# A change to a kernel

A Trainium2 kernel in raw Bass. Each change is traced through the code before it is run; then its result is given, and at the end why.

## The inputs

From the reference program:

~~~python
D_MODEL = 1024
BATCH = 1
SEQ = 256
DEPTH = 1
CHUNK = 64
N_ATTN_HEADS = 8
HEAD_DIM = 64
ATTN_WIDTH = N_ATTN_HEADS * HEAD_DIM
CONV_GROUPS = 8
CONV_WIDTH_CH = 512
CONV_K = 3
Q_BLOCK = 128
FFN_HIDDEN = int(math.ceil(8 * D_MODEL / 3 / 256) * 256)
RMS_EPS = 1e-6
_COLS = [ATTN_WIDTH, ATTN_WIDTH, ATTN_WIDTH, N_ATTN_HEADS,
         CONV_WIDTH_CH, CONV_WIDTH_CH, CONV_WIDTH_CH,
         D_MODEL, D_MODEL]
IN_COLS = sum(_COLS)
_SPLITS = list(np.cumsum(_COLS)[:-1])
DEPTH_2 = 2
N_MIXERS = 2
N_HEADS = 8
HEAD_DIM_2 = D_MODEL // N_HEADS
DIFF_HALF = HEAD_DIM_2 // 2
MOBA_BLOCK = 256
MOBA_TOPK = 3
D_FF = -(-8 * D_MODEL // (3 * 256)) * 256
N_BUCKETS = 32
MAX_EXACT = N_BUCKETS // 2
MAX_DISTANCE = 2048
N_MOBA_LAYERS = (DEPTH_2 + 1) // 2
N_DIFF_LAYERS = DEPTH_2 // 2
NEG_INF = -1e30
_drawn_inputs = setup_inputs
def setup_inputs(seed=0):
    out = dict(first_inputs(seed))
    for name, value in second_inputs(seed + 1).items():
        if name != "x":
            out[name + "_2"] = value
    return out
def setup_inputs(seed=0):
    import zlib
    import numpy as np
    out = dict(_drawn_inputs(seed))
    spreads = {}
    factors = {'ada_b_2': 3.645}
    for name, (base, spread) in spreads.items():
        noise = np.random.default_rng([zlib.crc32(name.encode()), seed]).standard_normal(out[name].shape)
        drawn = base * np.exp(spread * noise) if base else spread * noise
        out[name] = __import__('jax').numpy.asarray(drawn.astype(out[name].dtype))
    for name, factor in factors.items():
        out[name] = (out[name] * factor).astype(out[name].dtype)
    return out
~~~

## The kernel

This version passes the check below. Parts that the changes do not touch are left out, as marked.

~~~python
import math
from contextlib import ExitStack
import concourse.bass as bass
from concourse import mybir
F32 = mybir.dt.float32
F32R = mybir.dt.float32r
ALU = mybir.AluOpType
ACT = mybir.ActivationFunctionType
AX_X = mybir.AxisListType.X
P = 128
S = 256
NT = S // P
D = 1024
KC = D // P
H = 8
HD1 = 64
AW = H * HD1
AC = AW // P
HD2 = D // H
DIFF = HD2 // 2
FF = -(-8 * D // (3 * 256)) * 256
FG = FF // 256
BUCKETS = 32
EPS = 1e-6
NEG = -1e30
LAMBDA_INIT = 0.8 - 0.6 * math.exp(-0.3 * 1)
SLAB = 2048
# ... lines 28 to 34 stand in the diff
MOD_GAIN = {(layer, part, what): N_MOD + KC * (4 * layer + 2 * part + (what == 2))
            for layer in range(2) for part in range(2) for what in (1, 2)}
IDENT, FLIP, TRI, ONES = 0, P, 2 * P, 3 * P
MASK = ONES + P
N_CONST = MASK + S
BIAS_W = 3 * P
GAIN_SLOT = {"mix": 0, "ffn": 1, (0, 0): 2, (0, 1): 0, (1, 0): 1, (1, 1): 2}
W0, W1 = slice(0, P), slice(P, 3 * P)
# ... lines 43 to 67 left out
def load_order():
# ... lines 69 to 71 left out
    after = {}
    for b, (lo, hi) in enumerate(plan):
        for k in range(KC):
            at = lo + k * (hi - lo) // (KC - 1) if b else (4 + k if k < 2 else 14 + 2 * (k - 2))
# ... lines 76 to 80 left out
STREAM = load_order()
SLOT = {m: i % N_RAW for i, (kind, m) in enumerate(STREAM) if kind == "main"}
def moving_order(blocks):
    first = [(0, i, c) for i, cs in enumerate(blocks) for c in cs]
# ... lines 85 to 87 left out
        self.sem, self.count, self.at = sem, 0, {}
    def up(self, *keys, by=1):
        self.count += by
        for key in keys:
            assert key not in self.at, key
            self.at[key] = self.count
        return self.sem, by
class Lane:
    def __init__(self, engine):
        self.engine, self.passed, self.next, self.slabs = engine, {}, 0, 0
    def wait_ge(self, signal, *keys):
        for key in keys:
            while key not in signal.at:
                yield
            value = signal.at[key]
            if self.passed.get(id(signal), 0) < value:
                self.passed[id(signal)] = value
                self.engine.wait_ge(signal.sem, value)
    def items(self, n):
        while self.slabs <= n and self.next < len(STREAM):
            i, (kind, m) = self.next, STREAM[self.next]
            self.next += 1
            self.slabs += kind == "main"
            yield i, kind, m
# ... lines 112 to 118 left out
def build_program(nc, dram, out):
    with ExitStack() as ctx:
        def sb(name, shape, dt=F32):
            return ctx.enter_context(nc.sbuf_tensor(name, shape, dt))
        signals = []
        def sig(name):
            signals.append(Signal(ctx.enter_context(nc.semaphore(name))))
            return signals[-1]
        with ExitStack() as arriving:
            raw = [arriving.enter_context(nc.sbuf_tensor(f"raw{i}", [P, SLAB], F32)) for i in range(N_RAW)]
        low = [sb(f"low{i}", [P, SLAB], F32R) for i in range(N_RAW)]
        high = [sb(f"high{i}", [P, SLAB], F32R) for i in range(N_HI)]
        x_res = sb("x_res", [P, NT, D])
        h_hi = sb("h_hi", [P, KC, S], F32R)
        h_lo = sb("h_lo", [P, KC, S], F32R)
# ... lines 134 to 136 left out
        work_v = sb("work_v", [P, NT, D])
        bias = sb("bias", [P, H, S])
        gain = [sb(f"gain{i}", [P, D]) for i in range(3)]
# ... lines 140 to 144 left out
        prob_t = [sb(f"prob_t{i}", [P, 3 * P]) for i in range(2)]
        const = sb("const", [P, N_CONST])
        cols = sb("cols", [P, N_COLUMNS])
        mod_cols = sb("mod_cols", [P, 8, KC])
        stat = sb("stat", [P, 32])
# ... lines 150 to 153 left out
        wf_raw = sb("wf_raw", [P, KC * H])
# ... lines 155 to 160 left out
        ident_r = sb("ident_r", [H, H], F32R)
        diff_stat = sb("diff_stat", [P, NT * H])
        minus_half = sb("minus_half", [P, NT * H])
        psum = [ctx.enter_context(nc.psum_tensor(f"psum{i}", [P, 512], F32)) for i in range(8)]
# ... lines 165 to 173 stand in the diff
        gain_in = [sig(f"gain_in{i}") for i in range(3)]
        stored = sig("stored")
        rounded, squared, affined, evacuated, hi_made, exped, probs_copied, small_act = (sig(n) for n in (
            "rounded", "squared", "affined", "evacuated", "hi_made", "exped", "probs_copied", "small_act"))
        rest, summed, modulated, joined, scaled, h_hi_made, h_lo_made, gained, x_made, produced, lo_made = (sig(n) for n in (
            "rest", "summed", "modulated", "joined", "scaled", "h_hi_made", "h_lo_made", "gained", "x_made", "produced", "lo_made"))
        squared_dve = sig("squared_dve")
# ... lines 181 to 187 stand in the diff
        flip = const[:, FLIP:FLIP + P]
        tri = const[:, TRI:ONES + P]
        mask = const[:, MASK:MASK + S]
        work_a = work[:, 0:NT * D]
        work_b = work[:, NT * D:].rearrange("p (k n) -> p k n", k=KC)
        heads = work[:, :].rearrange("p (h n) -> p h n", h=H)
        qT = work_b[:, 0:AC, :]
        kT = work_b[:, AC:2 * AC, :]
# ... lines 196 to 202 left out
        def col(name, a=0, n=None):
            o, w = COLUMNS[name]
            return cols[:, o + a:o + a + (w if n is None else n)]
        def half_of(t, c):
            return slice((2 * t + c) * 512, (2 * t + c + 1) * 512)
        def tile_of(t):
            return slice(t * P, (t + 1) * P)
        def pair(i):
            return psum[i][:, :].rearrange("p (k n) -> p k n", k=2)
        bank_of = {}
        owner = {i: [] for i in range(8)}
        turn = [0]
        def bank(key, *freed, at=None):
            if at is None:
                at = turn[0] % 4
                turn[0] += 1
            for signal, done in owner[at]:
                yield from pe.wait_ge(signal, done)
            owner[at] = list(freed)
# ... lines 222 to 229 stand in the diff
            at = 4 * layer + 2 * part
            return mod_cols[:, at, :], mod_cols[:, at + 1, :], [(modulated, (layer, part, 0)), (modulated, (layer, part, 1))]
        GROUPS = [[(0, 4), (4, 8)], [(0, 2), (2, 6), (6, 8)]]
        PIECES = [[[(0, 2), (2, 4)], [(4, 8)]], [[(0, 1), (1, 2)], [(2, 4), (4, 6)], [(6, 8)]]]
        ALL_PIECES = [[p for g in PIECES[t] for p in g] for t in range(NT)]
        def pe_turn(stage, t):
            for g, (a, b) in enumerate(GROUPS[t]):
# ... lines 237 to 243 stand in the diff
        def act_affine(stage, t, g):
            scale, shift, given = columns_of(stage)
            a, b = GROUPS[t][g]
            yield from act.wait_ge(turned, (stage, t, g))
            for signal, key in given:
                yield from act.wait_ge(signal, key)
            for k in range(a, b):
                o, to = psum[bank_of[stage, t, g]][:, (k - a) * P:(k - a + 1) * P], work_b[:, k, tile_of(t)]
                if shift is None:
                    m = nc.scalar.activation(to, o, ACT.Copy, scale=scale[:, k:k + 1])
# ... lines 254 to 266 stand in the diff
                *h_lo_made.up(*((stage, t, k) for k in range(a, b))))
        def act_square(src, key, t, c, base):
            nc.scalar.activation(work_v[:, t, c * 512:(c + 1) * 512], src, ACT.Square, scale=D ** -0.5,
# ... lines 270 to 276 stand in the diff
            yield from pool.wait_ge(signal, key)
            yield from pool.wait_ge(small_pool, "halves")
            nc.gpsimd.tensor_tensor(sums, sums, minus_half[:, 0:n], ALU.pow).then_inc(*powed.up(key))
        def dve_scale_x(stage, t):
            yield from dve.wait_ge(powed, ("x", stage, t))
            for c in range(2):
                nc.vector.tensor_scalar(work_a[:, half_of(t, c)], x_res[:, t, c * 512:(c + 1) * 512],
                                        stat[:, 2 * t:2 * t + 1], None, ALU.mult).then_inc(*scaled.up((stage, t, c)))
        POST = {0: ("out1", "mix"), 1: (("down", 0), "ffn"), 2: ("moba_o", (0, 0)), 3: (("down", 1), (0, 1)),
# ... lines 286 to 291 left out
        def act_post_norm(stage):
            tag, _ = POST[stage]
            for signal, key in FREE[stage]:
                yield from act.wait_ge(signal, key)
            def square_y(t, c):
                yield from act.wait_ge(slab, ("sum", tag, t, c))
# ... lines 298 to 316 left out
        def dve_gain(stage, t, c):
            slot = GAIN_SLOT[POST[stage][1]]
            yield from dve.wait_ge(squared, ("y", stage, t, c))
            nc.vector.tensor_tensor(work_a[:, half_of(t, c)], psum[4 + 2 * t + c][:, :],
                                    gain[slot][:, c * 512:(c + 1) * 512], ALU.mult).then_inc(*gained.up((stage, t, c)))
        def dve_post_norm(stage):
# ... lines 323 to 325 left out
            def make_x(t):
# ... lines 327 to 330 left out
                for c in range(2):
                    x = x_res[:, t, c * 512:(c + 1) * 512]
                    nc.vector.scalar_tensor_tensor(
                        out=x, in0=work_a[:, half_of(t, c)], scalar=stat[:, 4 + 2 * t:5 + 2 * t], in1=x,
                        op0=ALU.mult, op1=ALU.add).then_inc(*x_made.up((stage, t, c)))
# ... lines 336 to 357 left out
        def dve_modulation(layer, part, what):
# ... lines 359 to 363 left out
            if what == 0:
                nc.vector.tensor_tensor(place, o, b, ALU.add).then_inc(*modulated.up(key))
                return
            nc.vector.scalar_tensor_tensor(out=o, in0=o, scalar=2.0 - what, in1=b, op0=ALU.add, op1=ALU.add).then_inc(
# ... lines 368 to 370 left out
            nc.vector.tensor_tensor(place, o, mod_given[:, g:g + KC], ALU.mult).then_inc(*modulated.up(key))
        def pool_gain(layer, part, stage):
# ... lines 373 to 375 left out
            nc.gpsimd.dma_start(column, gain_col[:, n, :], allow_slow_non_contiguous=True).then_inc(*gain_out[n].up("column", by=16))
# ... lines 377 to 379 left out
            nc.gpsimd.dma_start(gain[slot][:, :], gain_dram[n].partition_broadcast(P)).then_inc(
                *gain_in[slot].up((layer, part), by=16))
        def sp_load(i):
            kind, m = STREAM[i]
            src = dram["ada"][m] if kind == "ada" else dram[MAIN[m][0]][MAIN[m][1]]
            if i >= N_RAW:
                before, b = STREAM[i - N_RAW]
# ... lines 387 to 397 stand in the diff
            nc.vector.tensor_tensor(low[i % N_RAW][:, s], raw[i % N_RAW][:, s], high[n % N_HI][:, s].bitcast(F32),
                                    ALU.subtract).then_inc(*rest.up(key))
        def dve_sum(i, m):
            raw_rows = raw[i % N_RAW][:, :].rearrange("p (a n) -> p a n", a=2)
            yield from dve.wait_ge(raw_in[i % N_RAW], i)
            yield from dve.wait_ge(small_act, "c")
            for a in range(2):
                w = raw_rows[:, a, :]
                last = nc.vector.tensor_tensor_reduce(
                    out=w, in0=w, in1=c_row[:, :], scale=1.0, scalar=0.0, op0=ALU.mult, op1=ALU.add,
                    accum_out=mod_raw[:, 2 * m + a:2 * m + a + 1])
            section, at = divmod(m, KC // 2)
# ... lines 410 to 436 left out
        h_tok = (lambda k, t: h_hi[:, k, tile_of(t)], lambda k, t: h_lo[:, k, tile_of(t)])
# ... lines 438 to 441 left out
        def pe_still(name, index, data, ready, freed, alias=(), kcs=KC, n_chunks=2):
            n = NUM[name, index]
            hi, lo = data
            yield from pe.wait_ge(rest, n)
            wh = high[n % N_HI][:, :].rearrange("p (k n) -> p k n", k=kcs)
            wl = low[SLOT[n]][:, :].rearrange("p (k n) -> p k n", k=kcs)
            for b, j0 in enumerate(range(0, n_chunks, 2)):
                o = yield from bank((name, index, b), *freed[b])
                for k in range(kcs):
                    for signal, key in ready(k):
                        yield from pe.wait_ge(signal, key)
                    for j in (j0, j0 + 1):
                        to = o[:, (j - j0) * S:(j - j0 + 1) * S]
                        a, r = wh[:, k, j * P:(j + 1) * P], wl[:, k, j * P:(j + 1) * P]
                        first, last = k == 0 and j == j0, k == kcs - 1
                        nc.tensor.matmul(to, a, hi(k), start=first, stop=False)
                        nc.tensor.matmul(to, a, lo(k), start=False, stop=False)
                        m = nc.tensor.matmul(to, r, hi(k), start=False, stop=last and j > j0)
            m.then_inc(*slab.up(n, (name, index), *alias))
        def pe_moving(name, parts, data, ready, kcs, k_all, freed, tag, between={}):
            hi, lo = data
            parts_n, seen = [NUM[name, p[0]] for p in parts], set()
            for t, i, c in moving_order([p[2] for p in parts]):
# ... lines 465 to 479 stand in the diff
                    vh, vl = wh[:, k, j * 512:(j + 1) * 512], wl[:, k, j * 512:(j + 1) * 512]
                    nc.tensor.matmul(psum[b][:, :], hi(k0 + k, t), vh, start=first, stop=False)
                    nc.tensor.matmul(psum[b][:, :], hi(k0 + k, t), vl, start=False, stop=False)
                    m = nc.tensor.matmul(psum[b][:, :], lo(k0 + k, t), vh, start=False, stop=last)
                done = t == NT - 1 and c == blocks[-1]
                final = k0 + kcs == k_all
                m.then_inc(*slab.up(*((n,) if done else ()), *((("sum", tag, t, c),) if final else ())))
                if (t, i, c) in between:
                    yield from between[t, i, c]()
        def freed_by_norm(stage):
            return lambda t, c: [(gained, (stage, t, c)), (squared, ("y", stage, t, c))]
        def freed_by_values(tag):
            return lambda t, c: [(evacuated, ("values", tag, t, c))]
# ... lines 493 to 495 left out
        def pe_wide(name, data, ready, stage, first={}, second={}):
# ... lines 497 to 500 left out
        def act_values(tag, c):
            for t in range(NT):
                yield from act.wait_ge(slab, ("sum", tag, t, c))
                nc.scalar.activation(work_v[:, t, c * 512:(c + 1) * 512], psum[4 + 2 * t + c][:, :], ACT.Copy).then_inc(
                    *evacuated.up(("values", tag, t, c)))
        FFN = [("gate_up1", "down1", 0, 0, 1), ("gate_up2", "down2", 0, 2, 3), ("gate_up2", "down2", 1, 4, 5)]
# ... lines 507 to 510 left out
        def pe_down(f, *groups, between={}):
            _, down, base, _, behind = FFN[f]
# ... lines 513 to 517 left out
        def pe_rows(f, t):
            gate_up, _, base, before, _ = FFN[f]
            o = yield from bank(("rows", f, t), (evacuated, ("silu row", f, t)), (produced, ("row", f, t)))
            for a in range(2):
                n = NUM[gate_up, base * 2 * FG + a * FG]
                yield from pe.wait_ge(rest, n)
# ... lines 524 to 526 left out
                for k in range(KC):
                    yield from pe.wait_ge(h_lo_made, (before, t, k))
# ... lines 529 to 556 left out
        def pe_ffn(f, meanwhile={}):
            gate_up, _, base, before, behind = FFN[f]
# ... lines 559 to 573 left out
        def act_ffn(f):
            gate_up, down, base, _, _ = FFN[f]
# ... lines 576 to 594 left out
        def dve_ffn(f, meanwhile={}):
            gate_up, down, base, _, _ = FFN[f]
# ... lines 597 to 667 left out
        def dve_biased(tag, h, i):
# ... lines 669 to 672 left out
            for t, w in enumerate((W0, W1)):
# ... lines 674 to 677 left out
                else:
                    m = nc.vector.tensor_tensor_reduce(
                        out=z[:, w], in0=o[:, w], in1=bias[:, h, P:S] if t == 0 else bias[:, h, :],
                        scale=1.0, scalar=-3e38, op0=ALU.add, op1=ALU.max, accum_out=s[:, 6 + t:7 + t])
# ... lines 682 to 732 left out
        def act_y_hi(tag, k, signal, done, src, scale=1.0):
# ... lines 734 to 737 left out
        def dve_y_lo(tag, k, src, scale=None):
# ... lines 739 to 747 left out
        def pe_attend1(n):
# ... lines 749 to 761 left out
            if n < H:
# ... lines 763 to 767 left out
                def minus_c(o, w):
                    row = ident_r[:, h:h + 1].to_broadcast([H, P])
# ... lines 770 to 845 left out
        def act_apply_pairs(*pairs):
            for h, _ in pairs:
                yield from act.wait_ge(produced, ("o", h))
                for a in range(2 * NT):
                    yield from act.wait_ge(squared, ("o", h, a - 1) if a else ("o", h - 2, 2 * NT - 1) if h else ("x", 3, 1, 1))
                    nc.scalar.activation(
                        lam_pr[:, :], heads[:, h + a // NT, tile_of(a % NT)], ACT.Square,
                        accum_out=diff_stat[:, NT * h + a:NT * h + a + 1]).then_inc(*squared.up(("o", h, a)))
        def dve_apply_pairs(*pairs):
            for h, _ in pairs:
                yield from dve.wait_ge(applied, ("diff", h))
                nc.vector.tensor_copy(heads[:, h:h + 2, 0:S], pair(bank_of["o", h])).then_inc(*produced.up(("o", h)))
                sums = diff_stat[:, NT * h:NT * h + 2 * NT]
                yield from dve.wait_ge(squared, ("o", h, 2 * NT - 1))
                nc.vector.tensor_scalar(sums, sums, 1.0 / HD2, EPS, ALU.mult, ALU.add).then_inc(*joined.up(("o", h)))
        def dve_scale_pairs(*pairs):
            for h0 in pairs:
                yield from dve.wait_ge(powed, ("o", h0))
                for h in (h0, h0 + 1):
# ... lines 865 to 867 left out
                    m.then_inc(*scaled.up(("o", h)))
        def pe_turn_pairs(*pairs):
            for h in (h for h0 in pairs for h in (h0, h0 + 1)):
                o = yield from bank(("rows", h), *y_bank("diff", h))
                yield from pe.wait_ge(scaled, ("o", h))
                for t in range(NT):
                    m = nc.tensor.transpose(o[:, tile_of(t)], heads[:, h, tile_of(t)], ident)
                m.then_inc(*turned.up(("rows", h)))
        def act_turn_pairs(*pairs):
            for h in (h for h0 in pairs for h in (h0, h0 + 1)):
                yield from act.wait_ge(turned, ("rows", h))
                yield from act_y_hi("diff", h, turned, ("rows", h), psum[bank_of["rows", h]][:, 0:S], subln_sc[:, 0:1])
        def dve_turn_pairs(*pairs):
            for h in (h for h0 in pairs for h in (h0, h0 + 1)):
                yield from dve.wait_ge(hi_made, ("diff", h))
                yield from dve_y_lo("diff", h, psum[bank_of["rows", h]][:, 0:S], subln_sc[:, 0:1])
# ... lines 884 to 899 stand in the diff
                for signal, key in ready(k):
                    yield from pe.wait_ge(signal, key)
                vh, vl = wf_hi[:, k * H:(k + 1) * H], wf_lo[:, k * H:(k + 1) * H]
                nc.tensor.matmul(o[0:H, 0:S], vh, h_hi[:, k, :], start=k == 0, stop=False)
                nc.tensor.matmul(o[0:H, 0:S], vh, h_lo[:, k, :], start=False, stop=False)
                m = nc.tensor.matmul(o[0:H, 0:S], vl, h_hi[:, k, :], start=False, stop=k == KC - 1)
            m.then_inc(*small_pe.up("logits"))
            yield from pe_moving("v1", [(1, KC // 2, (0,))], h_tok, ready, KC // 2, KC, freed_by_values("v1"), "v1")
# ... lines 908 to 910 left out
            m.then_inc(*small_pe.up("gates"))
# ... lines 912 to 916 left out
            yield from pe.wait_ge(small_dve, "logf")
            yield from pe.wait_ge(const_in, "const")
# ... lines 919 to 925 left out
            m.then_inc(*small_pe.up("sums"))
# ... lines 927 to 953 left out
            for tag, before, behind in (("moba", 1, 2), ("diff", 3, 4)):
                ready, v = h_ready(before), tag + "_v"
# ... lines 956 to 981 left out
                else:
# ... lines 983 to 986 left out
                    yield from pe_attend(tag, 9)
                    yield from pe_turn_pairs(0, 2)
                    yield from pe_apply_pairs((4, None), (6, None))
# ... lines 990 to 1012 stand in the diff
            yield from act.wait_ge(c_in, "c")
            nc.scalar.activation(c_row[:, :], c_row[:, :], ACT.Silu).then_inc(*small_act.up("c"))
            yield from act.wait_ge(small_dve, "u")
            nc.scalar.activation(a_f, u_f, ACT.Abs).then_inc(*small_act.up("abs"))
            yield from act.wait_ge(small_act, "abs")
            nc.scalar.activation(a_f, a_f, ACT.Exp, scale=-1.0).then_inc(*small_act.up("exp"))
            yield from act.wait_ge(small_dve, "one")
            nc.scalar.activation(l_f, a_f, ACT.Ln).then_inc(*small_act.up("ln"))
            yield from act.wait_ge(small_dve, "lambdas")
            nc.scalar.activation(lam_sb[:, 0:2], lam_sb[:, 0:2], ACT.Exp).then_inc(*small_act.up("lambdas"))
            def query(g):
                yield from act_next("qk1", g)
                yield from act.wait_ge(slab, ("qk1", g))
                yield from act.wait_ge(h_lo_made, ("in", 1, KC - 1))
                nc.scalar.activation(qT[:, 2 * g:2 * g + 2, :], pair(bank_of["qk1", g, 0]), ACT.Copy, scale=HD1 ** -0.5).then_inc(
# ... lines 1028 to 1030 left out
            yield from act.wait_ge(small_dve, "cq")
            nc.scalar.activation(ident_r[:, :], ident[0:H, 0:H], ACT.Copy)
            nc.scalar.activation(ck_hi[:, :], psum[bank_of["sums"]][0:H, S:2 * S], ACT.Copy).then_inc(*small_act.up("ck"))
# ... lines 1034 to 1037 left out
            for g in range(2):
                yield from act_next("mix", 2 + g)
                yield from act.wait_ge(slab, ("mix", 2 + g))
                nc.scalar.activation(zc[:, 2 * g:2 * g + 2, :], pair(bank_of["mix", 2 + g, 0]), ACT.Copy).then_inc(
# ... lines 1042 to 1045 left out
                for j in range(2 * g, 2 * g + 2):
                    yield from act.wait_ge(produced, ("z", g))
                    nc.scalar.activation(ya[:, j, :], zc[:, j, :], ACT.Copy, scale=col("conv", 3 * j + 2, 1)).then_inc(
                        *small_act.up(("tap", j)))
            for g in range(2):
                yield from act_next("mix", g)
                yield from act.wait_ge(produced, ("conv", g))
                nc.scalar.activation(y_hi[:, AC + 2 * g:AC + 2 * g + 2, :], ya[:, 2 * g:2 * g + 2, :], ACT.Copy).then_inc(
                    *hi_made.up(("conv", g)))
                yield from act_attend1(6 + g)
            for n, place in enumerate((gate_c, gate_a)):
                for g in range(4):
                    index = 6 + 4 * n + g
                    yield from act_next("mix", index)
                    yield from act.wait_ge(slab, ("mix", index))
                    yield from act.wait_ge(lo_made, ("conv", 1))
                    nc.scalar.activation(place[:, 2 * g:2 * g + 2, :], pair(bank_of["mix", index, 0]), ACT.Sigmoid).then_inc(
# ... lines 1063 to 1084 left out
            for tag, behind in (("moba", 2), ("diff", 4)):
# ... lines 1086 to 1088 left out
                for g in range(4):
                    for what, index, scale in (("q", g, Q_SCALE[tag]), ("k", 4 + g, 1.0)):
                        yield from act_next(tag + "_qk", index)
                        yield from act.wait_ge(slab, (tag + "_qk", index))
                        if g == 0 and what == "q":
                            yield from act.wait_ge(h_lo_made, (behind - 1, 1, KC - 1))
                        to = heads[:, 2 * g:2 * g + 2, 0:S] if what == "q" else heads[:, 2 * g:2 * g + 2, S:2 * S]
                        nc.scalar.activation(to, pair(bank_of[tag + "_qk", index, 0]), ACT.Copy, scale=scale).then_inc(
# ... lines 1097 to 1127 left out
                    yield from act_apply_pairs((4, None), (6, None))
                    yield from wide("diff_o", ({}, {0: lambda: act_turn_pairs(4, 6)}))
                yield from act_post_norm(behind)
                yield from act_ffn(1 if tag == "moba" else 2)
# ... lines 1132 to 1164 stand in the diff
            yield from dve_next("v1", 1)
            yield from dve.wait_ge(small_pe, "gates")
            yield from dve.wait_ge(cols_in, "cols")
            nc.vector.tensor_tensor(u_f, psum[bank_of["gates"]][:, 0:NT * H], col("b_f"), ALU.add).then_inc(*small_dve.up("u"))
            yield from dve.wait_ge(small_act, "exp")
            nc.vector.tensor_scalar(a_f, a_f, 1.0, None, ALU.add).then_inc(*small_dve.up("one"))
            yield from dve.wait_ge(small_act, "ln")
            nc.vector.scalar_tensor_tensor(out=logf, in0=u_f, scalar=0.0, in1=l_f, op0=ALU.min, op1=ALU.subtract).then_inc(
                *small_dve.up("min"))
            yield from dve.wait_ge(small_dve, "min")
            nc.vector.tensor_scalar(nlogf, logf, -1.0, None, ALU.mult).then_inc(*small_dve.up("logf"))
# ... lines 1176 to 1179 left out
            m.then_inc(*small_dve.up("products"))
            yield from dve.wait_ge(small_dve, "products")
            nc.vector.tensor_reduce(lam_sb[:, 0:2], lam_pr[:, :].rearrange("p (a n) -> p a n", a=2), AX_X, ALU.add).then_inc(
                *small_dve.up("lambdas"))
            yield from dve.wait_ge(small_act, "lambdas")
            nc.vector.scalar_tensor_tensor(out=lam_sb[:, 2:3], in0=lam_sb[:, 0:1], scalar=LAMBDA_INIT, in1=lam_sb[:, 1:2],
                                           op0=ALU.add, op1=ALU.subtract).then_inc(*small_dve.up("lambda"))
            nc.vector.tensor_scalar(subln_sc[:, :], col("subln"), 1.0 - LAMBDA_INIT, None, ALU.mult).then_inc(*small_dve.up("subln"))
            def key(g):
                yield from dve_next("qk1", 2 + g)
                yield from dve.wait_ge(slab, ("qk1", 2 + g))
                nc.vector.tensor_copy(kT[:, 2 * g:2 * g + 2, :], pair(bank_of["qk1", 2 + g, 0])).then_inc(*produced.up(("k1", g)))
            yield from dve_next("qk1", 0)
            yield from key(0)
            yield from dve.wait_ge(small_pe, "sums")
            nc.vector.tensor_copy(c_q[:, :], psum[bank_of["sums"]][:, 0:NT * H]).then_inc(*small_dve.up("cq"))
            yield from dve.wait_ge(small_act, "ck")
            nc.vector.tensor_tensor(ck_lo[:, :], psum[bank_of["sums"]][0:H, S:2 * S], ck_hi[:, :].bitcast(F32), ALU.subtract).then_inc(
# ... lines 1198 to 1202 left out
            for g in range(2):
# ... lines 1204 to 1207 left out
                yield from dve.wait_ge(slab, ("mix", 4 + g))
                yield from dve.wait_ge(evacuated, ("zc", g))
                nc.vector.tensor_tensor(zc[:, two, :], pair(bank_of["mix", 4 + g, 0]), zc[:, two, :], ALU.mult).then_inc(
# ... lines 1211 to 1236 left out
            for n, place in enumerate((gate_c, gate_a)):
                for half in range(2):
                    yield from dve_next("branch", 2 * n + half, AHEAD + n * (half + 1))
                    for b in range(2):
# ... lines 1241 to 1249 left out
                        nc.vector.tensor_tensor(gate_a[:, two, :], gate_a[:, two, :], gate_c[:, two, :], ALU.add).then_inc(
                            *produced.up(("merged", g)))
                        yield from dve.wait_ge(hi_made, ("merged", g))
                        nc.vector.tensor_tensor(h_lo[:, two, :], gate_a[:, two, :], h_hi[:, two, :].bitcast(F32), ALU.subtract).then_inc(
# ... lines 1254 to 1265 left out
            for tag, behind in (("moba", 2), ("diff", 4)):
# ... lines 1267 to 1296 left out
                    yield from dve_apply_pairs((4, None), (6, None))
                    yield from dve_scale_pairs(4, 6)
                    yield from wide("diff_o", ({}, {0: lambda: dve_turn_pairs(4, 6)}))
                yield from dve_post_norm(behind)
# ... lines 1301 to 1313 stand in the diff
                slot = GAIN_SLOT[name]
                nc.gpsimd.dma_start(gain[slot][:, :], dram[name + "_post"][0].partition_broadcast(P)).then_inc(
                    *gain_in[slot].up(name, by=16))
            yield from pool_post_norm(0)
# ... lines 1318 to 1325 left out
            for h in range(0, H, 2):
                yield from pool_power(joined, ("o", h), diff_stat[:, NT * h:NT * h + 2 * NT], 2 * NT)
            yield from pool_post_norm(4)
# ... lines 1329 to 1343 stand in the diff
                    s = slice(c * 512, (c + 1) * 512)
                    nc.sync.dma_start(out[t * P:(t + 1) * P, s], x_res[:, t, s]).then_inc(*stored.up((t, c), by=16))
            yield from sp.wait_ge(stored, (NT - 1, 1))
        write_together(signals, [tensor(), scalar(), vector(), gpsimd(), sync()])
def kernel(**inputs):
# ... lines 1349 to 1356 left out
    def columns(v):
        return v.reshape(-1, P).T
    w_in = a["w_in"][0]
    rest = 3 * AW + H
# ... lines 1361 to 1363 left out
    half = BUCKETS // 2
    far = half + (np.log(n / half) / math.log(2048 / half) * (BUCKETS - half)).astype(np.int32)
    bucket = np.where(rel < half, rel, np.minimum(far, BUCKETS - 1))
    bucket = np.where(rel < 0, BUCKETS, bucket)
    bucket_of = (bucket[None, :] == np.arange(BUCKETS + 1)[:, None]).astype(np.float32)
    const = np.zeros((P, N_CONST), np.float32)
    row, s = np.arange(P)[:, None], np.arange(S)[None, :]
    const[:, IDENT:IDENT + P] = np.eye(P)
    const[:, ONES:ONES + P] = 1.0
    const[:, FLIP:FLIP + P] = np.eye(P)[::-1]
# ... lines 1374 to 1380 stand in the diff
        "lam": np.broadcast_to(a["diff_lambda_2"][0].reshape(1, -1), (P, 4 * DIFF)),
    }
    arrays = {
        "x": a["x"][0],
        "cols": np.concatenate([small[k] for k in COLUMNS], axis=1),
        "const": const,
# ... lines 1387 to 1391 left out
        "mix": slabs(w_in[:, rest:], KC, 256),
        "branch": np.concatenate([slabs(a["w_branch"][0, i], AC, 512) for i in range(2)]),
        "out1": slabs(a["w_out"][0], KC // 2, 512),
        "gate_up1": slabs(a["w_gate_up"][0], KC, 256),
        "down1": slabs(a["w_down"][0], 2, D),
        "gate_up2": np.concatenate([slabs(a["ffn_w_in_2"][i], KC, 256) for i in range(2)]),
        "down2": np.concatenate([slabs(a["ffn_w_out_2"][i], 2, D) for i in range(2)]),
# ... lines 1399 to 1405 stand in the diff
        arrays[name + "_v"] = slabs(w[:, 2 * D:], KC // 2, 512)
        arrays[name + "_o"] = slabs(a[name + "_w_o_2"][0], KC // 2, 512)
    nc = bacc.Bacc("TRN2", target_bir_lowering=False, num_devices=1, dynamic_dma_scratch_size=2048)
    arrays = {"in_" + k: put(v) for k, v in arrays.items()}
    dram = {k[3:]: nc.dram_tensor(k, v.shape, mybir.dt.from_np(v.dtype), kind="ExternalInput").ap() for k, v in arrays.items()}
    out = nc.dram_tensor("out", (S, D), F32, kind="ExternalOutput").ap()
    build_program(nc, dram, out)
    result = run(nc, [arrays], core_ids=[0])
    return result.results[0]["out"].reshape(1, S, D)
~~~

## The check

Each version is built for the chip and then run in the instruction-level simulator with its race detector on. The run must end, and the outputs must be finite and agree with the reference within bounds. A version can fail by a data race, a semaphore race, a deadlock, NaN or inf, wrong values, a read of memory that it has not written, or a refusal by the build. The simulator fills memory that was never written with NaN and refuses most reads of bytes that still belong to an earlier tile.

## Change 1, to the kernel above

~~~diff
--- before.py
+++ after.py
@@ -28,7 +28,7 @@
 N_RAW, N_HI = 8, 6
 AHEAD = 3
 COLUMNS = {}
-for _name, _n in (("mix_pre", KC), ("ffn_pre", KC), ("conv", 3 * AC), ("subln", 1), ("b_f", NT * H), ("lam", 4 * DIFF)):
+for _name, _n in (("ffn_pre", KC), ("conv", 3 * AC), ("subln", 1), ("b_f", NT * H), ("lam", 4 * DIFF)):
     COLUMNS[_name] = (sum(w for _, w in COLUMNS.values()), _n)
 N_COLUMNS = sum(w for _, w in COLUMNS.values())
 N_MOD = 12 * KC
@@ -165,9 +165,9 @@
         gain_dram = nc.dram_tensor("gain_dram", (4, D), F32, kind="Internal").ap()
         bias_dram = nc.dram_tensor("bias_dram", (H, BIAS_W), F32, kind="Internal").ap()
         raw_in = [sig(f"raw_in{i}") for i in range(N_RAW)]
-        raw_first = sig("raw_first")
+        raw_first = [sig(f"raw_first{i}") for i in range(2)]
         x_in = [sig(f"x_in{t}") for t in range(NT)]
-        const_in, cols_in, ident_in, wf_in = (sig(n) for n in ("const_in", "cols_in", "ident_in", "wf_in"))
+        const_in, cols_in, ident_in, wf_in, row_in = (sig(n) for n in ("const_in", "cols_in", "ident_in", "wf_in", "row_in"))
         table_in, table_out, diagonal_in = (sig(n) for n in ("table_in", "table_out", "diagonal_in"))
         c_in, mod_in = sig("c_in"), sig("mod_in")
         gain_out = [sig(f"gain_out{i}") for i in range(4)]
@@ -181,7 +181,6 @@
         biased, topped, inverted, weighted, small_dve = (sig(n) for n in ("biased", "topped", "inverted", "weighted", "small_dve"))
         slab, turned, scored, applied, gathered, small_pe = (sig(n) for n in (
             "slab", "turned", "scored", "applied", "gathered", "small_pe"))
-        scaled_pool = sig("scaled_pool")
         powed, small_pool = sig("powed"), sig("small_pool")
         pe, act, dve, pool, sp = Lane(nc.tensor), Lane(nc.scalar), Lane(nc.vector), Lane(nc.gpsimd), Lane(nc.sync)
         ident = const[:, IDENT:IDENT + P]
@@ -222,8 +221,6 @@
             bank_of[key] = at
             return psum[at]
         def columns_of(stage):
-            if stage == "in":
-                return col("mix_pre"), None, [(cols_in, "cols")]
             if stage == 0:
                 return col("ffn_pre"), None, [(cols_in, "cols")]
             layer, part = {1: (0, 0), 2: (0, 1), 3: (1, 0), 4: (1, 1)}[stage]
@@ -237,7 +234,7 @@
                 o = yield from bank((stage, t, g), (affined, (stage, t, b - 1)), at=7 if g == 2 else None)
                 for k in range(a, b):
                     yield from pe.wait_ge(ident_in, "ident")
-                    yield from pe.wait_ge(*((scaled_pool, k // 4) if stage == "in" and t else (scaled, (stage, t, k // 4))))
+                    yield from pe.wait_ge(scaled, (stage, t, k // 4))
                     at = t * D + k * P
                     m = nc.tensor.transpose(o[:, (k - a) * P:(k - a + 1) * P], work_a[:, at:at + P], ident)
                 m.then_inc(*turned.up((stage, t, g)))
@@ -254,13 +251,39 @@
                 else:
                     m = nc.scalar.activation(to, o, ACT.Identity, scale=scale[:, k:k + 1], bias=shift[:, k:k + 1])
                 m.then_inc(*affined.up((stage, t, k)))
+        FIRST = [(0, 2), (2, 4), (4, 8)]
+        def pe_first(t):
+            for g in range(2):
+                o = yield from bank(("in", t, g), *((h_lo_made, ("in", t, k)) for k in range(4 * g, 4 * g + 4)))
+                yield from pe.wait_ge(ident_in, "ident")
+                yield from pe.wait_ge(scaled, ("in", t, g))
+                for k in range(4):
+                    at = t * D + (4 * g + k) * P
+                    m = nc.tensor.transpose(o[:, k * P:(k + 1) * P], work_a[:, at:at + P], ident)
+                m.then_inc(*turned.up(("in", t, g)))
+        def first_of(t, a, b):
+            o = psum[bank_of["in", t, a // 4]][:, (a % 4) * P:(a % 4 + b - a) * P]
+            return o.rearrange("p (k n) -> p k n", n=P)
+        def act_first(t, a, b):
+            yield from act.wait_ge(turned, ("in", t, a // 4))
+            nc.scalar.activation(h_hi[:, a:b, tile_of(t)], first_of(t, a, b), ACT.Copy).then_inc(*hi_made.up(("in", t, a)))
+        def dve_first(t, a, b):
+            yield from dve.wait_ge(hi_made, ("in", t, a))
+            nc.vector.tensor_tensor(h_lo[:, a:b, tile_of(t)], first_of(t, a, b), h_hi[:, a:b, tile_of(t)].bitcast(F32),
+                                    ALU.subtract).then_inc(*h_lo_made.up(*(("in", t, k) for k in range(a, b))))
+        def dve_scale_first(t):
+            yield from dve.wait_ge(powed, ("x", "in", t))
+            for c in range(2):
+                yield from dve.wait_ge(small_pe, ("row", c))
+                nc.vector.scalar_tensor_tensor(
+                    out=work_a[:, half_of(t, c)], in0=x_res[:, t, c * 512:(c + 1) * 512], scalar=stat[:, 2 * t:2 * t + 1],
+                    in1=psum[5 + 2 * c][:, :], op0=ALU.mult, op1=ALU.mult).then_inc(*scaled.up(("in", t, c)))
         H_USED = {0: [("sum", "out1", t, 1) for t in range(NT)], 1: [("up", 0)] * NT, 2: [("sum", "moba_v", 1, 1)] * NT,
                   3: [("up", 1)] * NT, 4: [("sum", "diff_v", 1, 1)] * NT}
         def dve_split_h(stage, t, a, b):
             s, w = slice(a, b), tile_of(t)
             yield from dve.wait_ge(affined, (stage, t, b - 1))
-            if stage != "in":
-                yield from dve.wait_ge(slab, H_USED[stage][t])
+            yield from dve.wait_ge(slab, H_USED[stage][t])
             nc.vector.tensor_copy(h_hi[:, s, w], work_b[:, s, w]).then_inc(*h_hi_made.up((stage, t, a)))
             yield from dve.wait_ge(h_hi_made, (stage, t, a))
             nc.vector.tensor_tensor(h_lo[:, s, w], work_b[:, s, w], h_hi[:, s, w].bitcast(F32), ALU.subtract).then_inc(
@@ -270,7 +293,7 @@
                                  accum_out=stat[:, base + 2 * t + c:base + 2 * t + c + 1]).then_inc(*squared.up(key))
         def dve_join(key, t, base):
             a = stat[:, base + 2 * t:base + 2 * t + 1]
-            yield from dve.wait_ge(squared, (*key, 0), *(() if key[1] == "in" else ((*key, 1),)))
+            yield from dve.wait_ge(squared, (*key, 0), *(() if key == ("x", "in", 0) else ((*key, 1),)))
             nc.vector.scalar_tensor_tensor(out=a, in0=a, scalar=EPS, in1=stat[:, base + 2 * t + 1:base + 2 * t + 2],
                                            op0=ALU.add, op1=ALU.add).then_inc(*joined.up(key))
         def pool_power(signal, key, sums, n):
@@ -387,11 +410,12 @@
                 yield from sp.wait_ge(*((slab, b) if before == "main" else (summed, b)))
             nc.sync.dma_start(raw[i % N_RAW][:, :], src).then_inc(*raw_in[i % N_RAW].up(i, by=16))
         def act_round(i, n, s=slice(0, SLAB), key=None):
-            yield from act.wait_ge(*((raw_first, "a") if key == (0, "a") else (raw_in[i % N_RAW], i)))
+            yield from act.wait_ge(*((raw_in[i % N_RAW], i) if key in (None, (0, 2)) else (raw_first[key[1]], key)))
             if n >= N_HI:
                 yield from act.wait_ge(slab, n - N_HI)
             nc.scalar.activation(high[n % N_HI][:, s], raw[i % N_RAW][:, s], ACT.Copy).then_inc(
                 *rounded.up(n if key is None else key))
+        FIRST_PIECES = [slice(0, 512), slice(512, 1024), slice(1024, SLAB)]
         def dve_rest(i, n, s=slice(0, SLAB), key=None):
             key = n if key is None else key
             yield from dve.wait_ge(rounded, key)
@@ -465,15 +489,15 @@
                 (_, k0, blocks), n = parts[i], parts_n[i]
                 if i not in seen:
                     seen.add(i)
-                    yield from pe.wait_ge(rest, (0, "a") if n == 0 else n)
+                    yield from pe.wait_ge(rest, (0, 0) if n == 0 else n)
                 wh = high[n % N_HI][:, :].rearrange("p (k n) -> p k n", k=kcs)
                 wl = low[SLOT[n]][:, :].rearrange("p (k n) -> p k n", k=kcs)
                 b, j = 4 + 2 * t + c, blocks.index(c)
                 if k0 == 0:
                     yield from bank((name, t, c), *freed(t, c), at=b)
                 for k in range(kcs):
-                    if n == 0 and k == kcs // 2:
-                        yield from pe.wait_ge(rest, n)
+                    if n == 0 and k in (1, 2):
+                        yield from pe.wait_ge(rest, (0, k))
                     for signal, key in ready(k0 + k, t):
                         yield from pe.wait_ge(signal, key)
                     first, last = k0 + k == 0, k0 + k == k_all - 1
@@ -884,16 +908,23 @@
         def values_part(index):
             return [(index, index % 2 * (KC // 2), (index // 2,))]
         def tensor():
-            blank = prob_t[0]
+            zeros, ones = prob_t[0][:, 0:P], prob_t[0][0:1, P:2 * P]
             def keep_busy(n):
                 for _ in range(n):
-                    nc.tensor.matmul(psum[7][:, 0:P], blank[:, 0:P], blank[:, 0:P], start=True, stop=True)
+                    nc.tensor.matmul(psum[3][:, 0:P], zeros, zeros, start=True, stop=True)
             yield from pe.wait_ge(small_dve, "blank")
-            keep_busy(14)
-            yield from pe_turn("in", 0)
-            keep_busy(10)
+            keep_busy(5)
+            yield from pe.wait_ge(small_dve, "ones")
+            yield from pe.wait_ge(row_in, "row")
+            for c in range(2):
+                o = yield from bank(("row", c), (scaled, ("in", 1, c)), at=5 + 2 * c)
+                nc.tensor.matmul(o[:, :], ones, gain[2][0:1, c * 512:(c + 1) * 512], start=True, stop=True).then_inc(
+                    *small_pe.up(("row", c)))
+            keep_busy(2)
+            yield from pe_first(0)
+            keep_busy(5)
             ready = h_ready("in")
-            yield from pe_moving("v1", [(0, 0, (0,))], h_tok, ready, KC // 2, KC, freed_by_values("v1"), "v1", {(0, 0, 0): lambda: pe_turn("in", 1)})
+            yield from pe_moving("v1", [(0, 0, (0,))], h_tok, ready, KC // 2, KC, freed_by_values("v1"), "v1", {(0, 0, 0): lambda: pe_first(1)})
             o = (yield from bank("gates", (produced, "logits"), (small_dve, "u")))
             yield from pe.wait_ge(small_dve, "wf")
             for k in range(KC):
@@ -990,23 +1021,29 @@
                     yield from pe_wide("diff_o", y_tok, rows, behind, {}, {(0, 0, 1): lambda: pe_turn_pairs(4, 6)})
                 yield from pe_ffn(1 if tag == "moba" else 2)
         def scalar():
+            nc.scalar.dma_start(x_res[:, 0, 512:], dram["x"][tile_of(0), 512:]).then_inc(*x_in[0].up("right", by=16))
             nc.scalar.dma_start(ident, dram["const"][:, IDENT:IDENT + P]).then_inc(*ident_in.up("ident", by=16))
-            for t in range(NT):
-                nc.scalar.dma_start(x_res[:, t, 512:], dram["x"][tile_of(t), 512:]).then_inc(*x_in[t].up("right", by=16))
+            second = FIRST_PIECES[1]
+            nc.scalar.dma_start(raw[0][:, second], dram["v1"][0][:, second]).then_inc(*raw_first[1].up((0, 1), by=16))
+            nc.scalar.dma_start(x_res[:, 1, 512:], dram["x"][tile_of(1), 512:]).then_inc(*x_in[1].up("right", by=16))
+            nc.scalar.dma_start(wf_raw[:, :], dram["wf"]).then_inc(*wf_in.up("wf", by=16))
             nc.scalar.dma_start(cols[:, :], dram["cols"]).then_inc(*cols_in.up("cols", by=16))
             yield from act.wait_ge(x_in[0], "left", "right")
             act_square(x_res[:, 0, 0:512], ("x", "in", 0, 0), 0, 0, 0)
+            for i, kind, m in act.items(0):
+                for n in range(2):
+                    yield from act_round(0, 0, FIRST_PIECES[n], (0, n))
             yield from act.wait_ge(x_in[1], "left", "right")
-            act_square(x_res[:, 1, 0:512], ("x", "in", 1, 0), 1, 0, 0)
-            for i, kind, m in act.items(0):
-                yield from act_round(0, 0, slice(0, SLAB // 2), (0, "a"))
-            yield from act_affine("in", 0, 0)
-            yield from act_round(0, 0, slice(SLAB // 2, SLAB))
-            yield from act_affine("in", 0, 1)
+            for c in range(2):
+                act_square(x_res[:, 1, c * 512:(c + 1) * 512], ("x", "in", 1, c), 1, c, 0)
+            for a, b in FIRST[:2]:
+                yield from act_first(0, a, b)
+            yield from act_round(0, 0, FIRST_PIECES[2], (0, 2))
+            yield from act_first(0, *FIRST[2])
             yield from act.wait_ge(wf_in, "wf")
             nc.scalar.activation(wf_hi[:, :], wf_raw[:, :], ACT.Copy).then_inc(*small_act.up("wf"))
-            for g in range(3):
-                yield from act_affine("in", 1, g)
+            for a, b in FIRST:
+                yield from act_first(1, a, b)
             yield from act_split(AHEAD)
             yield from act_next("v1", 1)
             yield from act_values("v1", 0)
@@ -1132,33 +1169,28 @@
                 yield from act_post_norm(behind + 1)
         def vector():
             nc.vector.memset(prob_t[0][:, 0:P], 0.0).then_inc(*small_dve.up("blank"))
-            def square_right(t):
-                x = x_res[:, t, 512:]
-                nc.vector.tensor_tensor_reduce(
-                    out=work_v[:, t, 512:], in0=x, in1=x, scale=1.0 / D, scalar=0.0, op0=ALU.mult, op1=ALU.add,
-                    accum_out=stat[:, 2 * t + 1:2 * t + 2]).then_inc(*squared_dve.up(t))
+            nc.vector.memset(prob_t[0][0:1, P:2 * P], 1.0).then_inc(*small_dve.up("ones"))
             yield from dve.wait_ge(x_in[0], "left", "right")
-            square_right(0)
-            yield from dve.wait_ge(squared_dve, 0)
+            x = x_res[:, 0, 512:]
+            nc.vector.tensor_tensor_reduce(
+                out=work_v[:, 0, 512:], in0=x, in1=x, scale=1.0 / D, scalar=0.0, op0=ALU.mult, op1=ALU.add,
+                accum_out=stat[:, 1:2]).then_inc(*squared_dve.up("right"))
+            yield from dve.wait_ge(squared_dve, "right")
             yield from dve_join(("x", "in", 0), 0, 0)
-            yield from dve.wait_ge(x_in[1], "left", "right")
-            square_right(1)
-            yield from dve.wait_ge(squared_dve, 1)
+            yield from dve_scale_first(0)
+            for i, kind, m in dve.items(0):
+                yield from dve_rest(0, 0, FIRST_PIECES[0], (0, 0))
+            yield from dve_first(0, *FIRST[0])
             yield from dve_join(("x", "in", 1), 1, 0)
-            yield from dve_scale_x("in", 0)
-            (a, b), *others = PIECES[0][0]
-            yield from dve_split_h("in", 0, a, b)
-            for i, kind, m in dve.items(0):
-                yield from dve_rest(0, 0, slice(0, SLAB // 2), (0, "a"))
-            for a, b in others:
-                yield from dve_split_h("in", 0, a, b)
-            yield from dve_rest(0, 0, slice(SLAB // 2, SLAB))
-            for a, b in PIECES[0][1]:
-                yield from dve_split_h("in", 0, a, b)
+            yield from dve_rest(0, 0, FIRST_PIECES[1], (0, 1))
+            yield from dve_first(0, *FIRST[1])
+            yield from dve_rest(0, 0, FIRST_PIECES[2], (0, 2))
+            yield from dve_scale_first(1)
+            yield from dve_first(0, *FIRST[2])
+            for a, b in FIRST:
+                yield from dve_first(1, a, b)
             yield from dve.wait_ge(small_act, "wf")
             nc.vector.tensor_tensor(wf_lo[:, :], wf_raw[:, :], wf_hi[:, :].bitcast(F32), ALU.subtract).then_inc(*small_dve.up("wf"))
-            for a, b in ALL_PIECES[1]:
-                yield from dve_split_h("in", 1, a, b)
             yield from dve_split(AHEAD)
             yield from dve.wait_ge(small_pe, "logits")
             nc.vector.tensor_copy(logits, psum[bank_of["gates"]][0:H, 0:S]).then_inc(*produced.up("logits"))
@@ -1301,13 +1333,10 @@
                 yield from dve_ffn(1 if tag == "moba" else 2)
                 yield from dve_post_norm(behind + 1)
         def gpsimd():
+            nc.gpsimd.dma_start(gain[2][0:1, :], dram["mix_pre"]).then_inc(*row_in.up("row", by=16))
             nc.gpsimd.memset(minus_half[:, :], -0.5).then_inc(*small_pool.up("halves"))
             for t in range(NT):
                 yield from pool_power(joined, ("x", "in", t), stat[:, 2 * t:2 * t + 1], 1)
-            yield from pool.wait_ge(powed, ("x", "in", 1))
-            for c in range(2):
-                nc.gpsimd.tensor_scalar(work_a[:, half_of(1, c)], x_res[:, 1, c * 512:(c + 1) * 512], stat[:, 2:3], None,
-                                        ALU.mult).then_inc(*scaled_pool.up(c))
             nc.gpsimd.dma_start(c_row[:, :], dram["c"].partition_broadcast(P)).then_inc(*c_in.up("c", by=16))
             nc.gpsimd.dma_start(mod_given[:, :], dram["mod_given"]).then_inc(*mod_in.up("given", by=16))
             for name in ("mix", "ffn"):
@@ -1329,15 +1358,15 @@
             yield from pool_gain(1, 1, 2)
             yield from pool_post_norm(5)
         def sync():
-            for t in range(NT):
-                nc.sync.dma_start(x_res[:, t, 0:512], dram["x"][tile_of(t), 0:512]).then_inc(*x_in[t].up("left", by=16))
-            first, half = dram["v1"][0], SLAB // 2
-            nc.sync.dma_start(raw[0][:, 0:half], first[:, 0:half]).then_inc(*raw_first.up("a", by=16))
-            nc.sync.dma_start(raw[0][:, half:], first[:, half:]).then_inc(*raw_in[0].up(0, by=16))
-            nc.sync.dma_start(const[:, FLIP:], dram["const"][:, FLIP:]).then_inc(*const_in.up("const", by=16))
-            nc.sync.dma_start(wf_raw[:, :], dram["wf"]).then_inc(*wf_in.up("wf", by=16))
+            nc.sync.dma_start(x_res[:, 0, 0:512], dram["x"][tile_of(0), 0:512]).then_inc(*x_in[0].up("left", by=16))
+            a, _, c = FIRST_PIECES
+            nc.sync.dma_start(raw[0][:, a], dram["v1"][0][:, a]).then_inc(*raw_first[0].up((0, 0), by=16))
+            nc.sync.dma_start(x_res[:, 1, 0:512], dram["x"][tile_of(1), 0:512]).then_inc(*x_in[1].up("left", by=16))
+            nc.sync.dma_start(raw[0][:, c], dram["v1"][0][:, c]).then_inc(*raw_in[0].up(0, by=16))
             for i in range(1, len(STREAM)):
                 yield from sp_load(i)
+                if i == 2:
+                    nc.sync.dma_start(const[:, FLIP:], dram["const"][:, FLIP:]).then_inc(*const_in.up("const", by=16))
             for t in range(NT):
                 for c in range(2):
                     yield from sp.wait_ge(x_made, (5, t, c))
@@ -1374,7 +1403,7 @@
     const[:, TRI:TRI + P] = row <= s[:, 0:P]
     const[:, MASK:MASK + S] = np.where(s > row + P, NEG, 0.0)
     small = {
-        "mix_pre": columns(a["norm_mix_pre"][0]), "ffn_pre": columns(a["norm_ffn_pre"][0]),
+        "ffn_pre": columns(a["norm_ffn_pre"][0]),
         "conv": a["conv_w"][0].reshape(3, AC, P).transpose(2, 1, 0).reshape(P, 3 * AC),
         "subln": columns(a["diff_subln_g_2"][0]),
         "b_f": np.broadcast_to(np.concatenate([a["b_f"][0]] * NT)[None, :], (P, NT * H)),
@@ -1399,7 +1428,7 @@
         "ada": np.concatenate([put(w.T.reshape(-1, 2, P, D).transpose(0, 2, 1, 3)).reshape(-1, P, SLAB) for w in a["ada_w_2"]]),
         "c": a["c_2"][0],
         "mod_given": np.concatenate([columns(a["ada_b_2"].reshape(-1)), columns(a["norm_g_2"].reshape(-1))], axis=1),
-        "mix_post": a["norm_mix_post"], "ffn_post": a["norm_ffn_post"],
+        "mix_pre": a["norm_mix_pre"], "mix_post": a["norm_mix_post"], "ffn_post": a["norm_ffn_post"],
     }
     for name, w in qkv.items():
         arrays[name + "_qk"] = slabs(w[:, 0:2 * D], KC, 256)
~~~

### Trace

1. The diff in order.
 - `mix_pre` leaves `COLUMNS`, so the `cols` offsets shift.
 - `raw_first` becomes two semaphores, `row_in` is added, and `scaled_pool` goes.
 - `columns_of` loses "in"; `pe_turn` waits on `scaled` in every case, no longer on `scaled_pool`.
 - New: `pe_first`, `first_of`, `act_first`, `dve_first`, `dve_scale_first`. They touch PSUM banks from `bank`, `h_hi`, `h_lo`, `work_a`, and banks 5 and 7.
 - `dve_split_h` waits on `H_USED` always; the `dve_join` condition changes.
 - `act_round` and `FIRST_PIECES` cut slab 0 into 512, 512 and 1024 columns; `pe_moving` waits at k = 0, 1, 2.
 - `tensor()`: `keep_busy` moves to bank 3, two row matmuls read `gain[2][0:1]` and `prob_t[0][0:1, P:2*P]`, then `pe_first(0)` and `pe_first(1)` run.
 - `scalar()`, `vector()`, `gpsimd()`, `sync()`: loads, squares and splits are reordered.
 - Host: `mix_pre` becomes its own array.

2. Columns. `small` loses `mix_pre` together with `COLUMNS`, and `cols` is concatenated by `for k in COLUMNS`. The offsets agree. `a["norm_mix_pre"]` had its `[0]` laid out as D values, so the array is (1, 1024) and matches `gain[2][0:1, :]`.

3. Does `gain[2]` collide with a later gain? `GAIN_SLOT[(0, 0)]` is 2, so `pool_gain(0, 0, …)` rewrites it. Its waits are left out. The gain it ships comes from a DVE product signalled by `modulated`. That DVE work follows `dve_scale_first`, which waited on `small_pe` ("row", c), provided it sits later in the vector queue as the printed start suggests. PE has then read the row. Nothing printed contradicts this.

4. Row matmuls. lhsT is [1, 128] of ones, rhs is [1, 512] fp32, and the output is [128, 512], one bank. The ones come from `memset(prob_t[0][0:1, P:2*P], 1.0)` with `small_dve` "ones", which PE waits for. The row bytes come under `row_in`, also awaited. Each has `start=True`. Banks 5 and 7 get owner `(scaled, ("in", 1, c))`. v1 with c=0 writes banks 4 and 6. The next request for 5 or 7 waits for the last DVE read of it; the t=0 read precedes it on the same engine. Safe.

5. The scaling operand mix: `in0` is SBUF and `in1` is the single PSUM tensor, which VectorE allows. `stat[:, 2t]` is fresh because of `powed`.

6. Squares. t=0: ACT writes stat column 0 and DVE column 1; `dve_join` waits `squared` ("x","in",0,0), and `squared_dve` was awaited. t=1: ACT writes columns 2 and 3, and the changed condition adds key ("x","in",1,1). Both halves of each tile are awaited under `x_in[t]` through "left" and "right". One load comes from each queue, and the wait reaches the total of 32, so neither half can stand in for the other.

7. Slab 0. Row k of v1 occupies columns 512k to 512k+511. k=0 needs piece (0,0), k=1 needs (0,1), and k=2 and 3 need (0,2). PE waits `rest` (0,0), then (0,1), then (0,2). ACT waits `raw_first[0]`, `raw_first[1]` and `raw_in[0]` respectively. DVE waits `rounded` under the same key, which carries the load's order too. Whether a hidden line still names key 0 of `rest` is not printed.

8. Does the start deadlock? DVE `dve_scale_first(0)` needs `powed` and the row matmuls, which need only early signals. `pe_first(0)` needs `scaled` ("in",0,g). ACT rounds two pieces, squares x tile 1, then runs `act_first(0, …)`. DVE alternates rests and firsts in an order ACT supplies. `dve_scale_first(1)` needs the tile 1 join, issued earlier. `pe_first(1)` follows v1 t=0, whose k stops at 3. There is no cycle.

9. Bank turns. `pe_first(0)` takes banks 0 and 1; `pe_first(1)` takes 2 and 3; "gates" then takes 0 with owner `h_lo_made` ("in",0,0..3). `keep_busy` on bank 3 precedes the transpose on the same PE queue. `h_lo_made` follows `hi_made`, so both readers are done before reuse. That closes PE against the readers.

10. Are the two readers ordered against each other? The old ACT read PSUM in `act_affine` and DVE read only `work_b`. Now both read PSUM. `FIRST` is (0,2), (2,4), (4,8). `first_of(0,0,2)` is psum[0] columns 0 to 255; `first_of(0,2,4)` is psum[0] columns 256 to 511: one bank, all four quadrants.

11. ACT order: `act_first(0,0,2)` increments `hi_made` ("in",0,0), then `act_first(0,2,4)` waits only `turned` ("in",0,0), already met. DVE order: `dve_rest` on piece 0, then `dve_first(0,0,2)` waits `hi_made` ("in",0,0) and reads psum[0]. No wait on ACT names `h_lo_made`, and DVE's wait is not for ACT's second read. So ACT on columns 256 to 511 and DVE on columns 0 to 255 of bank 0 are unordered, and the signal that starts DVE is the same moment ACT begins its next read. For t=1 the same pair repeats in bank 2, with ACT's (2,4) directly behind (0,2). The (4,8) piece has a bank of its own and is clean.

12. Does read against read in disjoint columns matter? The Trainium skill's page on PSUM states that ScalarE reading with VectorE reading in one bank and quadrant raises a collision, disjoint columns included, and returns wrong data. The kernel elsewhere orders such pairs without a data need: ACT waits `small_dve` "cq" before reading `bank_of["sums"]`, and `dve_gain` waits `squared` before reading the same bank. Nothing comparable stands here.

13. Remaining: the FLIP load now goes after slab 2 under the same `const_in`, which PE awaits before its sums. `wf_raw` is awaited by ACT. `h_hi` and `h_lo` slices match, and PE's `h_lo_made` carries ACT's write. `h_ready` is not shown.

14. Weighing: values, waits and liveness hold up. The first fault to be met is the unordered ACT and DVE reads of bank 0, repeated in bank 2. It should be reported as a PSUM bank conflict; the residual doubt is whether the detector counts two reads.

Verdict before the run: it fails with a data race (chance of passing: 37 in 100).

### Result

The version failed with a data race.

~~~text
PsumBankConflict: PSUM bank conflict (core 0): DVE READ(psum0) and the earlier Activation READ(psum0) both use PSUM bank 0, partitions 0-31, and nothing orders them: the earlier instruction is Activation instruction #13 and engine DVE is only synchronized with Activation instructions through #12.
Prior Instruction I-126 : ACT Activation out=[dt.float32r@h_hi_set+512:[[2048, 128], [256, 2], [1, 128]]] in=[dt.float32@psum0_set+256:[[512, 128], [1, 256]], 0, 1, 0] func=ActivationFunctionType.Copy  update:S[hi_made]++1
Current Instruction I-134 : DVE TensorTensor wait:S[hi_made]>=1 out=[dt.float32r@h_lo_set:[[2048, 128], [256, 2], [1, 128]]] in=[dt.float32@psum0_set:[[512, 128], [1, 256]], dt.float32@h_hi_set:[[2048, 128], [256, 2], [1, 128]]] op=AluOpType.subtract  update:S[h_lo_made]++1
~~~

## Trying a fix

Step 11 found this fault. `I-126` is ACT's `act_first(0, 2, 4)` on `psum0` columns from 256; `I-134` is DVE's `dve_first(0, 0, 2)`, whose `hi_made` wait stops at 1, the piece before. DVE must wait for both ACT reads, in bank 2 as well; its own wait does both.

~~~diff
--- before.py
+++ after.py
@@ -269,5 +269,5 @@
             nc.scalar.activation(h_hi[:, a:b, tile_of(t)], first_of(t, a, b), ACT.Copy).then_inc(*hi_made.up(("in", t, a)))
         def dve_first(t, a, b):
-            yield from dve.wait_ge(hi_made, ("in", t, a))
+            yield from dve.wait_ge(hi_made, ("in", t, max(a, 2)))
             nc.vector.tensor_tensor(h_lo[:, a:b, tile_of(t)], first_of(t, a, b), h_hi[:, a:b, tile_of(t)].bitcast(F32),
                                     ALU.subtract).then_inc(*h_lo_made.up(*(("in", t, k) for k in range(a, b))))
~~~

Pieces 0 and 2 now both wait for the key of piece 2, and piece 4 keeps its own, so DVE reads banks 0 and 2 after ACT has finished with them. ACT reaches piece 2 without waiting for DVE in between, so no cycle appears, and no count changes. The `h_lo_made` keys that free the banks now stand behind both ACT reads. What remains is a second fault behind the first, perhaps at `gain[2]`, whose later waits are left out. Chance of passing: 84 in 100.

The patched version passed the check.

The pass confirms that DVE's reads of banks 0 and 2 now follow both of ACT's; no chip ran the patched version. The patch cures the fault without a new wait: the existing one counts further. It gives up starting the subtraction of chunks 0 and 1 during ACT's copy of chunks 2 and 3. The forecast's doubt about `gain[2]` was a guess at left-out waits; the run met no fault there.

## Why change 1 failed

The deciding rule stands in the skill page on PSUM: two different engines must not be in one bank and quadrant together, reads against reads and disjoint columns included. Before the change `dve_split_h` read `work_b` in SBUF, so ACT alone read this stage's transposes from PSUM.

A chip can be harmed: when the reads overlap, that page gives `PSUM_COLLISION`, status 1004 and mostly wrong data for colliding readers. Whether this pair overlaps in time on a chip was not run.

The trace in hindsight. The verdict before the run was right. Steps 10 to 12 decided it, and they hold apart from one phrase.

Step 11's phrase "No wait on ACT names `h_lo_made`" is false as written. `query` has `act.wait_ge(h_lo_made, ("in", 1, KC - 1))`; the true fact is that none stands between `act_first(0, 0, 2)` and `act_first(0, 2, 4)`.

The result settles step 14's doubt: the checker does count two reads. The same pair in bank 2 for tile 1 is not in the message; the patch orders both banks, and no run tested either alone.

Step 3 (`pool_gain` reusing `gain[2]`) and the end of step 7 rested partly on left-out lines. The patched version keeps both arrangements and ran clean in the simulator.

To carry over. When a change makes ScalarE and VectorE both read matmul or transpose output from PSUM, check every pair of their reads that falls in one bank and one 32-partition quadrant: one read must be ordered after the other. Disjoint columns and read-only access do not make such a pair safe; different banks or different quadrants do.
